# A change to a kernel

A Trainium2 kernel in Tile. Each change is traced through the code before it is run; then its result is given, and at the end why.

## The inputs

From the reference program:

~~~python
D_MODEL = 1024
BATCH = 1
SEQ = 256
DEPTH = 2
N_A_LAYERS = DEPTH // 2
N_B_LAYERS = DEPTH - N_A_LAYERS
HEAD_DIM = 64
A_HEADS = D_MODEL // (2 * HEAD_DIM)
A_VDIM = 2 * HEAD_DIM
A_QK_WIDTH = A_HEADS * 2 * HEAD_DIM
A_V_WIDTH = A_HEADS * A_VDIM
B_HEADS = D_MODEL // HEAD_DIM
B_WIDTH = B_HEADS * HEAD_DIM
FFN_HIDDEN = 256 * ((8 * D_MODEL // 3 + 255) // 256)
BLOCK_Q = 128
NUM_BUCKETS = 32
MAX_DISTANCE = 128
N_MOD = 9
EPS = 1e-6
DEPTH_2 = 1
N_MEM = 256
SC_WIDTH = D_MODEL
SC_KERNEL = 3
CF_WIDTH = D_MODEL
CF_KERNEL = 31
XA_HEADS = 4
XA_HEAD_DIM = D_MODEL // XA_HEADS
PEER_HEADS = 8
PEER_NKEYS = 128
PEER_TOPK = 16
PEER_QDIM = 256
PEER_HALF = PEER_QDIM // 2
PEER_EXPERTS = PEER_NKEYS * PEER_NKEYS
PEER_CHUNK = 128
IN_COLS = 3 * SC_WIDTH + 2 * CF_WIDTH + 2 * D_MODEL
_drawn_inputs = setup_inputs
def setup_inputs(seed=0):
    out = dict(first_inputs(seed))
    for name, value in second_inputs(seed + 1).items():
        if name != "x":
            out[name + "_2"] = value
    return out
def setup_inputs(seed=0):
    import zlib
    import numpy as np
    out = dict(_drawn_inputs(seed))
    spreads = {}
    factors = {'norm_g': 3.036,
     'a_lambda': 4.542,
     'a_subln_g': 3.97,
     'kv_ada_b': 3.365,
     'kv_norm_g': 4.913,
     'cf_b_pw1_2': 4.069,
     'cf_conv_b_2': 2.688,
     'cf_ln_g_2': 3.91,
     'cf_ln_b_2': 4.441,
     'cf_b_pw2_2': 3.095,
     'norm_xa_g_2': 8.0,
     'norm_mem_g_2': 7.204,
     'final_norm_g_2': 8.036,
     'norm_peer_g_2': 8.0,
     'peer_u_2': 2.673}
    for name, (base, spread) in spreads.items():
        noise = np.random.default_rng([zlib.crc32(name.encode()), seed]).standard_normal(out[name].shape)
        drawn = base * np.exp(spread * noise) if base else spread * noise
        out[name] = __import__('jax').numpy.asarray(drawn.astype(out[name].dtype))
    for name, factor in factors.items():
        out[name] = (out[name] * factor).astype(out[name].dtype)
    return out
~~~

## The kernel

This version passes the check below. Parts that the changes do not touch are left out, as marked.

~~~python
import math
from contextlib import ExitStack, nullcontext
import numpy as np
import concourse.bass as bass
import concourse.tile as tile
from concourse import mybir
from concourse._compat import with_exitstack
F32 = mybir.dt.float32
F32R = mybir.dt.float32r
BF16 = mybir.dt.bfloat16
U32 = mybir.dt.uint32
AF = mybir.ActivationFunctionType
ALU = mybir.AluOpType
PSUM = bass.MemoryType.PSUM
D = 1024
T = 256
# ... lines 17 to 22 stand in the diff
NB = 32
LAM0 = 0.8 - 0.6 * math.exp(-0.3 * 0)
VEC = {}
_n = 0
for _name, _cnt in (
    ("norm_g", 48), ("ada_b", 144), ("kv_ada_b", 16), ("kv_norm_g", 8), ("final_g", 8),
    ("norm_mix_g_2", 8), ("cf_b_pw1_2", 16), ("sc_conv_w_2", 24), ("cf_conv_w_2", 248),
    ("cf_conv_b_2", 8), ("cf_ln_g_2", 8), ("cf_ln_b_2", 8), ("cf_b_pw2_2", 8),
    ("norm_xa_g_2", 8), ("norm_mem_g_2", 8), ("norm_peer_g_2", 8), ("a_subln_g", 1),
# ... lines 32 to 42 left out
def forward(ctx: ExitStack, tc: tile.TileContext, io, out, tap=None):
    nc = tc.nc
    pe, act, dve, pool, sync = nc.tensor, nc.scalar, nc.vector, nc.gpsimd, nc.sync
    const = ctx.enter_context(tc.tile_pool(name="const", bufs=1))
    xp = ctx.enter_context(tc.tile_pool(name="xp", bufs=1))
    hp = ctx.enter_context(tc.tile_pool(name="hp", bufs=1))
    ps = ctx.enter_context(tc.tile_pool(name="ps", bufs=4, space=PSUM))
    wkp = [None]
    BANKS = {"mm": 3, "lg": 2, "pt": 1, "po": 2}
    def bank(tag, shape):
        return ps.tile(shape, F32, tag=tag, name=tag, bufs=BANKS[tag])
    def mm_bank(shape):
        return bank("mm", shape)
    def work(tag, shape, dt=F32, bufs=2, pool_=None):
        return (pool_ or wkp[0]).tile(shape, dt, tag=tag, name=tag, bufs=bufs)
# ... lines 58 to 65 stand in the diff
    def v(name, i=0, n=1):
        c = VEC[name][0] + i
        return vec[:, c:c + n]
    class Weights:
        def __init__(self, pool_, raw_bufs, bufs):
            self.p, self.rb, self.b = pool_, raw_bufs, bufs
            self.raw = None
        def pieces(self, src, n=2048, whole=()):
            raw = self.p.tile([128, 2048], F32, tag="raw", name="raw", bufs=self.rb)
            sync.dma_start(out=raw[:, :n], in_=src)
            o = 0
            while o < n:
                m = min(1024, n - o)
                yield (raw[:, o:o + m],) if o // 1024 in whole else self.split(raw[:, o:o + m], m)
                o += m
        def split(self, r, m):
            hi = self.p.tile([128, 1024], F32R, tag="whi", name="whi", bufs=self.b)
            lo = self.p.tile([128, 1024], F32R, tag="wlo", name="wlo", bufs=self.b)
            act.activation(hi[:, :m], r, AF.Copy)
# ... lines 85 to 90 stand in the diff
            while background:
                try:
                    next(background[0])
                    break
                except StopIteration:
                    background.pop(0)
    def tick():
        rate[1] += rate[0]
        while rate[1] >= 1.0:
            rate[1] -= 1.0
            step()
    def mm3(o, a, b, start, stop):
# ... lines 103 to 110 stand in the diff
        act.activation(pair_hi, src, func, **kw)
        dve.tensor_tensor(pair_lo, src, pair_hi, op=ALU.subtract)
    class Stat:
        def __init__(self, on_pe=False):
            self.ps = bank("po", [128, 2, 128])
# ... lines 116 to 148 stand in the diff
            r = work("rstd", [128, 2], bufs=3)
            dve.tensor_tensor(r, r1, r1, op=ALU.mult)
            dve.tensor_tensor(r, self.ps[:, :, 0], r, op=ALU.mult)
            act.activation(r, r, AF.Sqrt, scale=1.0 / D, bias=eps_c)
            dve.reciprocal(r, r)
            return r
    def along_row(r):
        o = bank("pt", [128, T])
        for t in range(2):
# ... lines 158 to 183 stand in the diff
        for k in range(KT):
# ... lines 185 to 203 stand in the diff
        it = W.pieces(src)
        for half in range(2):
            p = next(it)
# ... lines 207 to 213 stand in the diff
        tick()
    wsk = ExitStack()
    wp = wsk.enter_context(tc.tile_pool(name="wp", bufs=1))
    wkp[0] = wsk.enter_context(tc.tile_pool(name="wk", bufs=1))
    W = Weights(wp, 3, 4)
    xkv = wsk.enter_context(tc.tile_pool(name="xkv", bufs=1))
    xa_k = xkv.tile([128, KT, T], F32, name="xa_k")
    xa_v = xkv.tile([128, 2, D], F32, name="xa_v")
    first = ExitStack()
    adap = first.enter_context(tc.tile_pool(name="adap", bufs=1))
    msk = ExitStack()
    memp = msk.enter_context(tc.tile_pool(name="memp", bufs=1))
    memT = memp.tile([128, KT, T], F32, name="memT")
    for k in (0, 4):
# ... lines 228 to 239 stand in the diff
        acc = const.tile([128, KT], F32, name=f"acc_{name}")
        for c in range(4):
# ... lines 242 to 252 stand in the diff
        dve.tensor_tensor(m, acc, bias, op=ALU.add)
        kind = name[-3:-1]
        if kind == "sc":
            g = v("kv_norm_g", 0, 8) if name[0] == "k" else v(
                "norm_g", (int(name[0]) * 3 + int(name[-1]) - 1) * 8, 8)
            dve.scalar_tensor_tensor(m, m, 1.0, g, op0=ALU.add, op1=ALU.mult)
        elif kind == "gt" and name[-1] != "2":
# ... lines 260 to 262 left out
    def ada_all():
        parts = [f"{k}{n}" for n in (1, 2, 3) for k in ("sh", "sc", "gt")]
        for layer in range(2):
            if layer == 1:
                for i, nm in enumerate(("k_sh1", "k_sc1")):
                    yield from ada_part(io["kv_ada"], 4 * i, v("kv_ada_b", 8 * i, 8), nm)
            for i, nm in enumerate(parts):
                yield from ada_part(io[f"ada{layer}"], 4 * i, v("ada_b", 72 * layer + 8 * i, 8),
                                    f"{layer}_{nm}")
    ada = ada_all()
    background.append(ada)
    def mod(name):
        while name not in mods:
# ... lines 276 to 286 stand in the diff
    rm = st.rstd()
    rm_row = memp.tile([128, T], F32, name="rm_row")
# ... lines 289 to 295 stand in the diff
    msk.close()
    rate[0] = 0.73
# ... lines 298 to 315 stand in the diff
                    ou = fm_one(next(it), h)
                sg = work("sil", [128, T], bufs=2)
                act.activation(sg, og, AF.Silu)
                pr = work("pr", [128, T], bufs=2)
                dve.tensor_tensor(pr, sg, ou, op=ALU.mult)
                split_into(ghi[:, j, :], glo[:, j, :], pr)
# ... lines 322 to 327 stand in the diff
                    for p in W.pieces(src[c]):
                        for k in range(8):
                            yield blk(p, k)
                    tick()
            wb = stream()
            for n in range(KT):
# ... lines 334 to 350 stand in the diff
        rb = ap_.tile([32, 8], F32, name="rb")
        sync.dma_start(out=oh, in_=io["t5"])
        sync.dma_start(out=rb, in_=io["rel_bias"])
# ... lines 354 to 356 left out
        pf = bank("lg", [8, 384])
        pe.matmul(pf, rb, oh, start=True, stop=True)
        gneg = ap_.tile([8, 384], F32, tag="w", name="gneg", bufs=2)
        dve.scalar_tensor_tensor(gneg, pf, -1.0, mrow, op0=ALU.mult, op1=ALU.add)
        TF = ap_.tile([128, 8, 256], F32, tag="ohi", name="TF")
# ... lines 362 to 385 left out
        ohi = ap_.tile([128, 8, 256], F32R, tag="ohi", name="ohi")
        olo = ap_.tile([128, 8, 256], F32R, name="olo")
# ... lines 388 to 392 left out
        def a_q(n, o):
# ... lines 394 to 398 left out
        def a_k(n, o):
# ... lines 400 to 402 left out
        def a_head(hd, ss):
# ... lines 404 to 407 left out
            for m in range(2):
                lg = bank("lg", [128, 384])
                pe.matmul(lg[:, 0:128], qT[:, m, 0:128], kT[:, 0:128], start=True, stop=True)
                pe.matmul(lg[:, 128:384], qT[:, m, 128:256], kT, start=True, stop=True)
                for t, (a, b) in enumerate(((0, 128), (128, 384))):
                    c = 2 * m + t
                    dve.tensor_tensor_reduce(
                        out=e[:, m, a:b], in0=lg[:, a:b], in1=TB[:, hd, 128 - a if t == 0 else 0:256],
                        scale=1.0, scalar=BIG, op0=ALU.add, op1=ALU.min, accum_out=nmx[:, c:c + 1])
                    act.activation(e[:, m, a:b], e[:, m, a:b], AF.Exp, scale=-1.0,
                                   bias=nmx[:, c:c + 1], accum_out=s[:, c:c + 1])
# ... lines 419 to 426 left out
            pt = bank("pt", [128, 384])
# ... lines 428 to 436 left out
            o = ap_.tile([128, 2, 128], F32, tag="on", name="on", bufs=4)
            act.activation(o, po, AF.Copy)
            for t in range(2):
                jk = work("sq", [128, T], bufs=3)
                act.activation(jk[:, :128], o[:, t, :], AF.Square, accum_out=ss[:, (hd % 2) * 2 + t:(hd % 2) * 2 + t + 1])
            return o
        def a_out(hd, o, rr):
# ... lines 444 to 446 left out
            pt = bank("po", [128, 256])
            for t in range(2):
                pe.transpose(pt[:, t * 128:(t + 1) * 128], o[:, t, :], ident)
            act.activation(ohi[:, hd, :], pt, AF.Copy, scale=g08)
            dve.scalar_tensor_tensor(olo[:, hd, :], pt, g08, ohi[:, hd, :], op0=ALU.mult, op1=ALU.subtract)
        def a_v(c):
# ... lines 453 to 460 stand in the diff
                a_v(g + 1)
            ss = ap_.tile([128, 4], F32, tag="ss", name="ss", bufs=2)
            now = []
            for hd in (2 * g, 2 * g + 1):
                now.append((hd, a_head(hd, ss)))
                if late:
                    a_out(*late.pop(0))
            rr = ap_.tile([128, 4], F32, tag="rr", name="rr", bufs=2)
            act.activation(rr, ss, AF.Sqrt, scale=1.0 / 128, bias=eps_c)
            dve.reciprocal(rr, rr)
            late = [(hd, o, rr) for hd, o in now]
        for x in late:
# ... lines 473 to 485 stand in the diff
    bsk = ExitStack()
    bp = bsk.enter_context(tc.tile_pool(name="bp", bufs=1))
    kA = bp.tile([128, 16, T], F32, name="kA")
    vB = bp.tile([128, 2, D], F32, name="vB")
    FN = bp.tile([16, T], F32, name="FN")
    pool.memset(kA[64:128], 0.0)
# ... lines 492 to 498 stand in the diff
        fb = kp.tile([16, 1], F32, name="fb")
        sync.dma_start(out=fg, in_=io["fgate_w"])
        sync.dma_start(out=fb, in_=io["fgate_b"])
        split_into(fgh, fgl, fg)
# ... lines 503 to 512 stand in the diff
        act.activation(az, zb, AF.Abs)
        act.activation(az, az, AF.Exp, scale=-1.0)
        act.activation(az, az, AF.Ln, bias=1.0)
        dve.scalar_tensor_tensor(zb, zb, 0.0, az, op0=ALU.min, op1=ALU.subtract)
        lft = kp.tile([128, 2, 16], F32, name="lft")
        pl = bank("lg", [128, 2, 16])
        for t in range(2):
            pe.transpose(pl[:, t, :], zb[:, t * 128:(t + 1) * 128], ident[0:16, 0:16])
        dve.tensor_copy(lft, pl)
        pc = bank("lg", [16, T])
        pe.matmul(pc[:, 0:128], lft[:, 0, :], tri, start=True, stop=True)
        pe.matmul(pc[:, 128:256], lft[:, 0, :], ones, start=True, stop=False)
        pe.matmul(pc[:, 128:256], lft[:, 1, :], tri, start=False, stop=True)
        FT = kp.tile([16, T], F32, name="FT")
        dve.tensor_copy(FT, pc)
        dve.tensor_scalar(FN, pc, -1.0, None, op0=ALU.mult)
# ... lines 529 to 545 stand in the diff
        pool.memset(mask[:, 0:128], 0.0)
        dve.tensor_tensor(mask[:, 128:256], tri, ident, op=ALU.subtract)
        dve.tensor_scalar(mask[:, 128:256], mask[:, 128:256], BIG, None, op0=ALU.mult)
# ... lines 549 to 552 left out
        def b_q(n, o):
            for i in range(2):
                act.activation(qA[0:64, 2 * n + i, :], o[64 * i:64 * i + 64, :], AF.Copy, scale=-0.125)
        def b_pair(n):
            po = bank("po", [128, 2, 2, 128])
            o = ap_.tile([128, 2, 128], F32, tag="on", name="on", bufs=2)
            cols = slice(n * 128, n * 128 + 128)
            for i in range(2):
                hd = 2 * n + i
                lg = bank("lg", [128, 384])
# ... lines 563 to 567 left out
                for t, (a, b) in enumerate(((0, 128), (128, 384))):
# ... lines 569 to 571 left out
                    act.activation(e[:, a:b], e[:, a:b], AF.Exp, scale=-1.0, bias=nmx[:, t:t + 1],
                                   accum_out=s_[:, t:t + 1])
                dve.reciprocal(s_, s_)
                pt = bank("pt", [128, 384])
                for j in range(3):
                    pe.transpose(pt[:, j * 128:(j + 1) * 128], e[:, j * 128:(j + 1) * 128], ident)
                wT = ap_.tile([128, 384], F32, tag="wT", name="wT", bufs=2)
                act.activation(wT, pt, AF.Copy)
# ... lines 580 to 582 left out
                d = slice(i * 64, i * 64 + 64)
                for t in range(2):
                    dve.tensor_scalar(o[:, t, d], po[:, i, t, d], s_[:, t:t + 1], None, op0=ALU.mult)
            pt = bank("po", [128, 256])
            for t in range(2):
                pe.transpose(pt[:, t * 128:(t + 1) * 128], o[:, t, :], ident)
# ... lines 589 to 622 stand in the diff
        gsc = cp.tile([128, KT, T], F32, name="gsc")
        gcf = cp.tile([128, KT, T], F32, name="gcf")
        pool.memset(cf[:, :, 0:30], 0.0)
        pool.memset(scx[:, :, 0:2], 0.0)
        ready = [0]
        def conv_cf():
            for i in range(KT):
                while i >= ready[0]:
                    yield
                dve.tensor_scalar(cfc[:, i, :], cf[:, i, 0:T], v("cf_conv_w_2", i * 31), v("cf_conv_b_2", i),
                                  op0=ALU.mult, op1=ALU.add)
# ... lines 634 to 637 left out
        held = {}
        def cf_evac(n, o):
# ... lines 640 to 660 left out
        def scb_evac(i, o):
            t = cp.tile([128, T], F32, tag="sct", name="sct", bufs=2)
            dve.tensor_scalar(t, scx[:, i, 0:T], v("sc_conv_w_2", i * 3), None, op0=ALU.mult)
            for j in (1, 2):
                dve.scalar_tensor_tensor(t, scx[:, i, j:j + T], v("sc_conv_w_2", i * 3 + j), t,
                                         op0=ALU.mult, op1=ALU.add)
            dve.tensor_tensor(t, t, o, op=ALU.mult)
            split_into(yhi[:, i, :], ylo[:, i, :], t)
            step(4)
        def gate_evac(n, o):
            act.activation((gsc if n < 8 else gcf)[:, n % 8, :], o, AF.Sigmoid)
# ... lines 672 to 678 stand in the diff
        if tap:
            tap("x_first", xT)
        proj_fm(W, "w_scx", h, scx_evac, whole=(1,), h32=h32)
        proj_fm(W, "w_scb", h, scb_evac, whole=(1,), h32=h32)
        proj_fm(W, "w_gate", h, gate_evac, whole=(1,), h32=h32)
        def sc_out(n, o):
            dve.tensor_tensor(gsc[:, n, :], gsc[:, n, :], o, op=ALU.mult)
            step(4)
        proj_fm(W, "sc_w_out", (yhi, ylo), sc_out)
# ... lines 688 to 694 left out
        act.activation(mu, pm, AF.Copy, scale=1.0 / D)
        st = Stat(on_pe=True)
        for i in range(KT):
            dve.tensor_tensor(cfc[:, i, :], cfc[:, i, :], mu, op=ALU.subtract)
            st.add(cfc[:, i, :])
        r = along_row(st.rstd())
        chi = cp.tile([128, KT, T], F32R, tag="phi", name="chi", bufs=2)
        clo = cp.tile([128, KT, T], F32R, tag="plo", name="clo", bufs=2)
        for i in range(KT):
            t = work("nt", [128, T], bufs=3)
            dve.tensor_tensor(t, cfc[:, i, :], r, op=ALU.mult)
            act.activation(cfc[:, i, :], t, AF.Silu, scale=v("cf_ln_g_2", i), bias=v("cf_ln_b_2", i))
            split_into(chi[:, i, :], clo[:, i, :], cfc[:, i, :])
        mhi = cp.tile([128, KT, T], F32R, tag="phi", name="mhi", bufs=2)
        mlo = cp.tile([128, KT, T], F32R, tag="plo", name="mlo", bufs=2)
        def pw2(n, o):
# ... lines 711 to 722 stand in the diff
        qs = {}
        def x_q(n, o):
            t = ap_.tile([128, 256], F32, tag="qT", name="qT", bufs=4)
            act.activation(t, o, AF.Copy, scale=1.0 / 16)
            qs[n] = t
        def x_head(hd):
            lg = bank("lg", [128, 2, T])
            for t in range(2):
                for d in range(2):
                    pe.matmul(lg[:, t, :], qs[2 * hd + d][:, t * 128:(t + 1) * 128], xa_k[:, 2 * hd + d, :],
# ... lines 733 to 742 left out
            pt = bank("pt", [128, 2, T])
            for m in range(2):
                for t in range(2):
                    pe.transpose(pt[:, m, t * 128:(t + 1) * 128], e[:, t, m * 128:(m + 1) * 128], ident)
            wT = ap_.tile([128, 2, T], F32, tag="wT", name="wT", bufs=2)
            act.activation(wT, pt, AF.Copy)
            po = bank("po", [128, 2, T])
            for d in range(2):
                c = hd * 256 + d * 128
                for m in range(2):
                    pe.matmul(po[:, d, :], xa_v[:, m, c:c + 128], wT[:, m, :], start=(m == 0), stop=(m == 1))
# ... lines 754 to 766 stand in the diff
    with tc.tile_pool(name="pw", bufs=1) as pw, tc.tile_pool(name="pe0", bufs=1) as p0:
        W = Weights(pw, 2, 3)
        S0 = p0.tile([128, MID, T], F32, name="S0")
        sel3 = p0.tile([128, 3, T], F32, name="sel3")
        def experts_u(e0, e1, evac):
            for c in range(e0 // 2, e1 // 2):
# ... lines 773 to 778 stand in the diff
            tops = tk.tile([128, 2, 16, 16], F32, name="tops")
            topi = tk.tile([128, 2, 16, 16], U32, name="topi")
            todo = []
            def q_evac(n, o):
                q = tk.tile([128, T], F32, tag="pq", name="pq", bufs=2)
                act.activation(q, o, AF.Copy)
                pss = bank("lg", [128, 2, 128])
                for t in range(2):
# ... lines 787 to 793 stand in the diff
                dve.match_replace(out=src, in_to_replace=val[:, 0:8], in_values=src, imm_value=NEG)
                dve.max(out=val[:, 8:16], in_=src)
                dve.max_index(out=idx[:, 8:16], in_max=val[:, 8:16], in_values=src)
            def topk():
# ... lines 798 to 803 left out
                iot = iota[:, 0:16].unsqueeze(1).unsqueeze(1).to_broadcast([128, 8, 16, 16])
                for t in range(2):
                    tv = tops[:, t].rearrange("p (h w) k -> p h w k", w=2)
                    ca = tk.tile([128, 8, 112], F32, tag="ca", name="ca", bufs=1)
                    for a0, a1, nb, c0 in ((0, 4, 16, 0), (4, 16, 4, 64)):
                        sh = [128, 8, a1 - a0, nb]
# ... lines 810 to 831 left out
                    res = tk.tile([128, 3, 128], F32, tag="res", name="res", bufs=1)
                    tf = topf.rearrange("p (h w) k -> p h w k", w=2)
                    for which in range(2):
                        eq = tk.tile([128, 8, 16, 16], F32, tag="eq", name="eq", bufs=1)
                        sh = [128, 8, 16, 16]
# ... lines 837 to 843 left out
                    gt = res[:, 2, :].rearrange("p (a b) -> p a b", a=8)
                    dve.tensor_tensor(gt, fs, fs[:, :, 0:1].to_broadcast([128, 8, 16]), op=ALU.subtract)
                    act.activation(gt, gt, AF.Exp)
                    gs = tk.tile([128, 8], F32, tag="gs", name="gs", bufs=1)
                    dve.tensor_reduce(gs, gt, axis=mybir.AxisListType.X, op=ALU.add)
                    dve.reciprocal(gs, gs)
                    dve.tensor_tensor(gt, gt, gs.unsqueeze(2).to_broadcast([128, 8, 16]), op=ALU.mult)
                    yield
                    pt = bank("pt", [128, 3, 128])
                    for i in range(3):
                        pe.transpose(pt[:, i, :], res[:, i, :], ident)
                    act.activation(sel3[:, :, t * 128:(t + 1) * 128], pt, AF.Copy)
# ... lines 856 to 865 stand in the diff
            background.clear()
            if tap:
                tap("sel3", sel3)
        with tc.tile_pool(name="pe1", bufs=1) as p1:
            wkp[0] = p1
            S1 = p1.tile([128, NI - MID, T], F32, name="S1")
            def group(g, m):
                pg = bank("lg", [128, 4, 128])
                for j in range(4):
                    t = 4 * g + j
                    A = p1.tile([128, 128], F32, tag="va", name="ohA", bufs=4)
# ... lines 877 to 885 left out
                ts = slice(4 * g, 4 * g + 4)
# ... lines 887 to 893 left out
            done = [0]
            def evac1(i, o):
# ... lines 896 to 899 left out
                if tau > 0:
                    t = work("sil", [128, T], bufs=1)
                    act.activation(t[:, :tau], o[:, :tau], AF.Gelu)
                    dve.tensor_tensor(S1[:, k, :tau], S1[:, k, :tau], t[:, :tau], op=ALU.mult)
                if done[0] < 64:
                    group(done[0], i + 1)
                    done[0] += 1
            experts_u(MID, NI, evac1)
# ... lines 908 to 913 stand in the diff
                    e = 2 * c + i
                    a = S0[:, e, :] if e < MID else S1[:, e - MID, :]
                    for t in range(2):
                        ph = p1.tile([128, 128], F32R, tag="va", name="vph", bufs=4)
                        pl = p1.tile([128, 128], F32R, tag="vb", name="vpl", bufs=4)
                        split_into(ph, pl, a[:, t * 128:(t + 1) * 128])
                        st_, sp_ = e == 0, e == NI - 1
                        for lh, rh, s0, s1 in ((ph, p[0], st_, False), (ph, p[1], False, False), (pl, p[0], False, sp_)):
                            for d in range(2):
                                pe.matmul(acc[t][d], lh, rh[:, d * 512:(d + 1) * 512], start=s0, stop=s1)
# ... lines 924 to 944 stand in the diff
def _fm(w):
    n = w.shape[1]
    a = w.reshape(8, 128, n // 256, 2, 128).transpose(2, 1, 3, 0, 4)
# ... lines 948 to 1015 left out
def program(arrays):
    import concourse.bacc as bacc
    nc = bacc.Bacc("TRN2", target_bir_lowering=False, num_devices=1)
    io = {n: nc.dram_tensor(n, a.shape, mybir.dt.from_np(a.dtype), kind="ExternalInput").ap()
# ... lines 1020 to 1030 left out
~~~

## The check

Each version is built for the chip and then run in the instruction-level simulator with its race detector on. The run must end, and the outputs must be finite and agree with the reference within bounds. A version can fail by a data race, a semaphore race, a deadlock, NaN or inf, wrong values, a read of memory that it has not written, or a refusal by the build. The simulator fills memory that was never written with NaN and refuses most reads of bytes that still belong to an earlier tile. Tile gives a tile its slot at its first write; tiles of one tag take their slots in the order in which the code first writes them, while other ready work may be reordered; a deadlock over slots is found when the kernel is built.

## Change 1, to the kernel above

~~~diff
--- before.py
+++ after.py
@@ -17,6 +17,7 @@
 KT = 8
 FH = 2816
 FKT = FH // 128
+TE = T + 2
 EPS = 1e-6
 BIG = 1e30
 NEG = -3.0e38
@@ -58,8 +59,10 @@
     cst = const.tile([128, 4, 128], F32, name="cst")
     vec = const.tile([128, NVEC], F32, name="vec")
     xT = xp.tile([128, KT, T], F32, name="xT")
-    ones = const.tile([128, 128], F32, name="ones")
+    ones0 = const.tile([128, 256], F32, name="ones0")
+    ones = ones0[:, 0:128]
     eps_c = const.tile([128, 1], F32, name="eps_c")
+    dve.memset(ones0, 0.0)
     dve.memset(ones, 1.0)
     dve.memset(eps_c, EPS)
     ident, flip, tri, iota = (cst[:, i, :] for i in range(4))
@@ -85,6 +88,7 @@
             dve.tensor_tensor(lo[:, :m], r, hi[:, :m], op=ALU.subtract)
             return hi, lo
     background = []
+    gate = [None]
     rate = [1.0, 0.0]
     def step(n=1):
         for _ in range(n):
@@ -103,8 +107,8 @@
         pe.matmul(o, a[0], b[0], start=start, stop=False)
         pe.matmul(o, a[0], b[1], start=False, stop=False)
         pe.matmul(o, a[1], b[0], start=False, stop=stop)
-    def sl(pair, *idx):
-        return pair[0][idx], pair[1][idx]
+    def tok(h, k, a=0, b=T):
+        return h[0][:, k, a:b], h[1][:, k, a:b]
     def blk(piece, k, n=128):
         return piece[0][:, k * n:(k + 1) * n], piece[1][:, k * n:(k + 1) * n]
     def split_into(pair_hi, pair_lo, src, func=AF.Copy, **kw):
@@ -116,33 +120,29 @@
             self.acc = None
             self.k = 0
             self.on_pe = on_pe
-            if on_pe:
-                self.ps2 = bank("lg", [128, 2, 128])
+        def sum(self, sq, first, last_):
+            for t in range(2):
+                o, b = (self.ps, ones0) if first and t == 0 else (self.ps[:, t, :], ones)
+                pe.matmul(o, sq[:, t * 128:(t + 1) * 128], b, start=first and t == 0,
+                          stop=last_ and t == 1, skip_group_check=True)
         def add(self, ap, scale=1.0):
             sq = work("sq", [128, T], bufs=3)
             act.activation(sq, ap, AF.Square, scale=scale)
             self.k += 1
             if self.on_pe:
-                pe.matmul(self.ps[:, 0, :], sq[:, 0:128], ones, start=(self.k == 1), stop=(self.k == KT))
-                pe.matmul(self.ps2[:, 0, :], sq[:, 128:256], ones, start=(self.k == 1), stop=(self.k == KT))
+                self.sum(sq, self.k == 1, self.k == KT)
             elif self.k == KT:
-                for t in range(2):
-                    ts = slice(t * 128, t * 128 + 128)
-                    pe.matmul(self.ps[:, t, :], self.acc[:, ts], ones, start=True, stop=False)
-                    pe.matmul(self.ps[:, t, :], sq[:, ts], ones, start=False, stop=True)
+                self.sum(self.acc, True, False)
+                self.sum(sq, False, True)
             elif self.acc is None:
                 self.acc = sq
             else:
-                acc = work("sqa", [128, T], bufs=3)
+                acc = work("sqa", [128, T], bufs=2)
                 pool.tensor_tensor(acc, self.acc, sq, op=ALU.add)
                 self.acc = acc
         def rstd(self):
             r = work("rstd", [128, 2], bufs=3)
-            if self.on_pe:
-                act.activation(r[:, 0:1], self.ps[:, 0, 0:1], AF.Sqrt, scale=1.0 / D, bias=eps_c)
-                act.activation(r[:, 1:2], self.ps2[:, 0, 0:1], AF.Sqrt, scale=1.0 / D, bias=eps_c)
-            else:
-                act.activation(r, self.ps[:, :, 0], AF.Sqrt, scale=1.0 / D, bias=eps_c)
+            act.activation(r, self.ps[:, :, 0], AF.Sqrt, scale=1.0 / D, bias=eps_c)
             dve.reciprocal(r, r)
             return r
         def rstd_after(self, r1):
@@ -158,26 +158,59 @@
             pe.matmul(o[:, t * 128:(t + 1) * 128], r[:, t:t + 1].to_broadcast([128, 128]), ident,
                       start=True, stop=True)
         return o
-    def normed(src, r, a, b=None, pool_=None, tag="h", keep=None):
-        p_ = pool_ or hp
-        r = along_row(r)
-        hi = p_.tile([128, KT, T], F32R, tag=tag + "hi", name="hi")
-        lo = p_.tile([128, KT, T], F32R, tag=tag + "lo", name="lo")
-        for k in range(KT):
-            t = work("nt", [128, T], bufs=3) if keep is None else keep[:, k, :]
-            dve.scalar_tensor_tensor(t, src[:, k, :], a[:, k:k + 1], r, op0=ALU.mult, op1=ALU.mult)
-            if b is None:
-                split_into(hi[:, k, :], lo[:, k, :], t)
-            else:
-                act.activation(hi[:, k, :], t, AF.Identity, bias=b[:, k:k + 1])
-                dve.scalar_tensor_tensor(lo[:, k, :], t, b[:, k:k + 1], hi[:, k, :],
-                                         op0=ALU.add, op1=ALU.subtract)
-        return hi, lo
+    def h_tiles():
+        return (hp.tile([128, KT, TE], F32R, tag="hhi", name="hi"), hp.tile([128, KT, TE], F32R, tag="hlo", name="lo"))
+    class Norm:
+        def __init__(self, a, b=None, h=None):
+            self.a, self.b = a, b
+            self.h = h_tiles() if h is None else h
+            if b is not None and h is None:
+                hi, lo = (t[:, :, T:TE] for t in self.h)
+                bb = b.unsqueeze(2).to_broadcast([128, KT, 2])
+                act.activation(hi, bb, AF.Copy)
+                dve.tensor_tensor(lo, bb, hi, op=ALU.subtract)
+        def add(self, k):
+            hi, lo = tok(self.h, k)
+            act.activation(hi, xT[:, k, :], AF.Copy, scale=self.a[:, k:k + 1])
+            dve.scalar_tensor_tensor(lo, xT[:, k, :], self.a[:, k:k + 1], hi, op0=ALU.mult, op1=ALU.subtract)
+        def scaled_by(self, st, r=None):
+            self.row = along_row(st.rstd() if r is None else r)
+            self.row_s = const.tile([128, T], F32, tag="row", name="row", bufs=1)
+            act.activation(self.row_s, self.row, AF.Copy)
+            return self
+        def pair(self, p0, p1, keep=None):
+            n = T if self.b is None else TE
+            o = [bank(t, [128, n]) for t in ("mm", "lg")]
+            for k in range(KT):
+                for oo, pp in zip(o, (p0, p1)):
+                    mm3(oo, blk(pp, k), tok(self.h, k, 0, n), k == 0, k == KT - 1)
+            self.scale(keep)
+            res = []
+            for oo in o:
+                t = work("fin", [128, T], bufs=2)
+                dve.tensor_tensor(t, oo[:, :T], self.row_s, op=ALU.mult)
+                if self.b is not None:
+                    c = work("finb", [128, 1], bufs=2)
+                    dve.tensor_copy(c, oo[:, T:T + 1])
+                    dve.tensor_scalar(t, t, c, None, op0=ALU.add)
+                res.append(t)
+            return res
+        def scale(self, keep=None, r=None):
+            row = self.row if r is None else along_row(r)
+            for k in range(KT):
+                hi, lo = tok(self.h, k)
+                t = work("nt", [128, T], bufs=3) if keep is None else keep[:, k, :]
+                dve.scalar_tensor_tensor(t, xT[:, k, :], self.a[:, k:k + 1], row, op0=ALU.mult, op1=ALU.mult)
+                if self.b is None:
+                    split_into(hi, lo, t)
+                else:
+                    act.activation(hi, t, AF.Identity, bias=self.b[:, k:k + 1])
+                    gate[0] = dve.scalar_tensor_tensor(lo, t, self.b[:, k:k + 1], hi, op0=ALU.add, op1=ALU.subtract)
     def fm_pair(p0, p1, h):
         o = [mm_bank([128, T]), mm_bank([128, T])]
         for k in range(KT):
             for oo, pp in zip(o, (p0, p1)):
-                mm3(oo, blk(pp, k), sl(h, slice(None), k), k == 0, k == KT - 1)
+                mm3(oo, blk(pp, k), tok(h, k), k == 0, k == KT - 1)
         return o
     def fm_one(p, h, h32=None):
         o = mm_bank([128, T])
@@ -185,19 +218,21 @@
             if len(p) == 1:
                 pe.matmul(o, p[0][:, k * 128:(k + 1) * 128], h32[:, k, :], start=(k == 0), stop=(k == KT - 1))
                 continue
-            mm3(o, blk(p, k), sl(h, slice(None), k), k == 0, k == KT - 1)
+            mm3(o, blk(p, k), tok(h, k), k == 0, k == KT - 1)
         return o
-    def proj_fm(W, name, h, consume, c0=0, c1=None, first=False, whole=(), h32=None):
+    def proj_fm(W, name, h, consume, c0=0, c1=None, whole=(), h32=None, ahead=None, norm=None, wide=False):
         src = io[name]
         for c in range(c0, src.shape[0] if c1 is None else c1):
-            it = W.pieces(src[c], whole=whole if not (first and c == c0) else ())
-            if first and c == c0:
-                for i, o in enumerate(fm_pair(next(it), next(it), h)):
-                    consume(2 * c + i, o)
-                tick()
-                continue
-            for i, p in enumerate(it):
-                consume(2 * c + i, fm_one(p, h, h32))
+            late = (norm is not None) + (norm is not None or wide) if c == c0 else norm is not None and c == c0 + 1
+            it = iter(ahead) if ahead and c == c0 else W.pieces(src[c], whole=() if late else whole)
+            if norm is not None and c == c0:
+                o = norm.pair(next(it), next(it), keep=h32)
+            elif late:
+                o = fm_pair(next(it), next(it), h)
+            else:
+                o = (fm_one(p, h, h32) for p in it)
+            for i, oo in enumerate(o):
+                consume(2 * c + i, oo)
             tick()
     def proj_tm(W, src, h, dst, scale=None):
         o = [mm_bank([128, T]), mm_bank([128, T])]
@@ -207,7 +242,7 @@
             for kk in range(4):
                 k = half * 4 + kk
                 for t in range(2):
-                    mm3(o[t], sl(h, slice(None), k, slice(t * 128, t * 128 + 128)),
+                    mm3(o[t], tok(h, k, t * 128, t * 128 + 128),
                         blk(p, kk, 256), k == 0, k == KT - 1)
         for t in range(2):
             act.activation(dst[:, t, :], o[t], AF.Copy, scale=1.0 if scale is None else scale[:, t:t + 1])
@@ -228,12 +263,7 @@
         sync.dma_start(out=memT[:, k:k + 4, :], in_=io["memT"][:, k:k + 4, :])
         if k == 0:
             sync.dma_start(out=vec, in_=io["vec"])
-    sync.dma_start(out=cst, in_=io["cst"])
-    cb = adap.tile([128, D], F32, name="cb")
-    sync.dma_start(out=cb, in_=bass.AP(tensor=io["c"].tensor, offset=io["c"].offset, ap=[[0, 128], [1, D]]))
-    act.activation(cb, cb, AF.Silu)
     mods = {}
-    gate = [None]
     def after_gate():
         return tc.issue_after(gate[0].ins) if gate[0] is not None else nullcontext()
     def ada_part(src, chunk0, bias, name):
@@ -242,11 +272,10 @@
             raw = adap.tile([128, 2, D], F32, tag="araw", name="araw", bufs=2)
             sync.dma_start(out=raw, in_=src[chunk0 + c])
             for i in range(2):
-                junk = adap.tile([128, D], BF16, tag="junk", name="junk", bufs=1)
                 with after_gate():
-                  dve.tensor_tensor_reduce(
-                    out=junk, in0=raw[:, i, :], in1=cb, scale=1.0, scalar=0.0,
-                    op0=ALU.mult, op1=ALU.add, accum_out=acc[:, 2 * c + i:2 * c + i + 1])
+                    dve.tensor_tensor_reduce(
+                        out=raw[:, i, :], in0=raw[:, i, :], in1=cb, scale=1.0, scalar=0.0,
+                        op0=ALU.mult, op1=ALU.add, accum_out=acc[:, 2 * c + i:2 * c + i + 1])
             if c < 3:
                 yield
         m = const.tile([128, KT], F32, name=f"mod_{name}")
@@ -276,11 +305,16 @@
             next(ada)
         return mods[name]
     gm_ = v("norm_mem_g_2", 0, 8)
-    hm = (hp.tile([128, KT, T], F32R, tag="hhi", name="hi"), hp.tile([128, KT, T], F32R, tag="hlo", name="lo"))
+    hm = h_tiles()
     for k in range(KT):
-        act.activation(hm[0][:, k, :], memT[:, k, :], AF.Copy, scale=gm_[:, k:k + 1])
-        dve.scalar_tensor_tensor(hm[1][:, k, :], memT[:, k, :], gm_[:, k:k + 1], hm[0][:, k, :],
-                                 op0=ALU.mult, op1=ALU.subtract)
+        hi, lo = tok(hm, k)
+        act.activation(hi, memT[:, k, :], AF.Copy, scale=gm_[:, k:k + 1])
+        dve.scalar_tensor_tensor(lo, memT[:, k, :], gm_[:, k:k + 1], hi, op0=ALU.mult, op1=ALU.subtract)
+    ahead = list(W.pieces(io["w_xk"][0]))
+    sync.dma_start(out=cst, in_=io["cst"])
+    cb = adap.tile([128, D], F32, name="cb")
+    sync.dma_start(out=cb, in_=bass.AP(tensor=io["c"].tensor, offset=io["c"].offset, ap=[[0, 128], [1, D]]))
+    act.activation(cb, cb, AF.Silu)
     st = Stat()
     for k in range(KT):
         st.add(memT[:, k, :])
@@ -289,7 +323,7 @@
     act.activation(rm_row, along_row(rm), AF.Copy)
     def xa_k_evac(n, o):
         dve.tensor_tensor(xa_k[:, n, :], o, rm_row, op=ALU.mult)
-    proj_fm(W, "w_xk", hm, xa_k_evac, first=True)
+    proj_fm(W, "w_xk", hm, xa_k_evac, wide=True, ahead=ahead)
     sync.dma_start(out=xT, in_=io["xT"])
     for c in range(4):
         proj_tm(W, io["w_xv"][c], hm, xa_v[:, :, c * 256:(c + 1) * 256], scale=rm)
@@ -298,18 +332,21 @@
     st = Stat()
     for k in range(KT):
         st.add(xT[:, k, :])
-    last = [None]
-    def residual(n, o, s, st):
-        last[0] = dve.scalar_tensor_tensor(xT[:, n, :], o, s, xT[:, n, :], op0=ALU.mult, op1=ALU.add)
+    def residual(n, o, s, st, norm):
+        dve.scalar_tensor_tensor(xT[:, n, :], o, s, xT[:, n, :], op0=ALU.mult, op1=ALU.add)
         st.add(xT[:, n, :])
-    def ffn(f, h, gate, more=None):
+        norm.add(n)
+    def ffn(f, norm, gate, following, more=None, done=False):
         with tc.tile_pool(name="ff", bufs=1) as fp:
             ghi = fp.tile([128, FKT, T], F32R, name="ghi")
             glo = fp.tile([128, FKT, T], F32R, name="glo")
             src = io[f"ffn_in{f}"]
+            h = norm.h
             for j in range(FKT):
                 it = W.pieces(src[j])
-                if j == 0:
+                if j == 0 and not done:
+                    og, ou = norm.pair(next(it), next(it))
+                elif j < 2:
                     og, ou = fm_pair(next(it), next(it), h)
                 else:
                     og = fm_one(next(it), h)
@@ -322,6 +359,7 @@
                 tick()
             s = mod(gate)
             st = Stat()
+            nxt = following()
             src = io[f"ffn_out{f}"]
             def stream():
                 for c in range(src.shape[0]):
@@ -334,17 +372,20 @@
                 o = mm_bank([128, T])
                 for k in range(FKT):
                     mm3(o, next(wb), (ghi[:, k, :], glo[:, k, :]), k == 0, k == FKT - 1)
-                residual(n, o, s[:, n:n + 1], st)
+                residual(n, o, s[:, n:n + 1], st, nxt)
                 if more is not None:
                     more.add(xT[:, n, :], scale=v("final_g", n))
-        return st
-    h = normed(xT, st.rstd(), mod("0_sc1"), mod("0_sh1"))
-    st = ffn(0, h, "0_gt1")
+        return st, nxt
+    def norm_of(sc, sh):
+        return Norm(mod(sc), mod(sh))
+    norm = norm_of("0_sc1", "0_sh1")
+    norm.scale(r=st.rstd())
+    st, norm = ffn(0, norm, "0_gt1", lambda: norm_of("0_sc2", "0_sh2"), done=True)
     if tap:
         tap("x_ffn0", xT)
     rate[0] = 0.0
     with tc.tile_pool(name="aa", bufs=1) as ap_:
-        h = normed(xT, st.rstd(), mod("0_sc2"), mod("0_sh2"))
+        h = norm.scaled_by(st).h
         V = ap_.tile([128, 2, D], F32, name="V")
         TB = ap_.tile([128, 8, 256], F32, name="TB")
         oh = ap_.tile([32, 384], F32, tag="w", name="oh", bufs=2)
@@ -453,8 +494,8 @@
             proj_tm(W, io["a_v"][c], h, V[:, :, c * 256:(c + 1) * 256])
         late = []
         for g in range(4):
-            proj_fm(W, "a_q", h, a_q, g, g + 1, first=(g == 0))
-            proj_fm(W, "a_k", h, a_k, g, g + 1)
+            proj_fm(W, "a_q", h, a_q, g, g + 1, norm=norm if g == 0 else None)
+            proj_fm(W, "a_k", h, a_k, g, g + 1, wide=(g == 0))
             if g == 0:
                 a_v(0)
             if g < 3:
@@ -473,13 +514,12 @@
             a_out(*x)
         s = mod("0_gt2")
         st = Stat()
-        proj_fm(W, "a_w_o", (ohi, olo), lambda n, o: residual(n, o, s[:, n:n + 1], st))
+        norm = norm_of("0_sc3", "0_sh3")
+        proj_fm(W, "a_w_o", (ohi, olo), lambda n, o: residual(n, o, s[:, n:n + 1], st, norm))
     if tap:
         tap("x_attn0", xT)
-    h = normed(xT, st.rstd(), mod("0_sc3"), mod("0_sh3"))
     rate[0] = 0.61
-    gate[0] = last[0]
-    st = ffn(1, h, "0_gt3")
+    st, norm = ffn(1, norm.scaled_by(st), "0_gt3", lambda: norm_of("k_sc1", "k_sh1"))
     rate[0] = 0.0
     if tap:
         tap("x_l0", xT)
@@ -492,7 +532,7 @@
     pool.memset(kA[64:66], 1.0)
     r = st.rstd()
     with tc.tile_pool(name="kvp", bufs=1) as kp:
-        hk = normed(xT, r, mod("k_sc1"), mod("k_sh1"), pool_=kp, tag="k")
+        hk = norm.scaled_by(st, r).h
         fg = kp.tile([128, KT, 16], F32, name="fg")
         fgh = kp.tile([128, KT, 16], F32R, name="fgh")
         fgl = kp.tile([128, KT, 16], F32R, name="fgl")
@@ -503,10 +543,10 @@
         def k_evac(n, o):
             for i in range(2):
                 act.activation(kA[0:64, 2 * n + i, :], o[64 * i:64 * i + 64, :], AF.Copy)
-        proj_fm(W, "kv_k", hk, k_evac, first=True)
+        proj_fm(W, "kv_k", hk, k_evac, norm=norm)
         z = mm_bank([16, T])
         for k in range(KT):
-            mm3(z, (fgh[:, k, :], fgl[:, k, :]), sl(hk, slice(None), k), k == 0, k == KT - 1)
+            mm3(z, (fgh[:, k, :], fgl[:, k, :]), tok(hk, k), k == 0, k == KT - 1)
         zb = kp.tile([16, T], F32, name="zb")
         dve.tensor_scalar(zb, z, fb, None, op0=ALU.add)
         az = kp.tile([16, T], F32, name="az")
@@ -529,17 +569,16 @@
         sync.dma_start(out=kA[64:65, :, :], in_=FT)
         for c in range(4):
             proj_tm(W, io["kv_v"][c], hk, vB[:, :, c * 256:(c + 1) * 256])
-    kv_last = [dve.memset(eps_c, EPS)]
-    h = normed(xT, r, mod("1_sc1"), mod("1_sh1"))
+    norm = Norm(mod("1_sc1"), mod("1_sh1"), h=norm.h)
+    norm.scale(r=r)
     rate[0] = 0.73
-    gate[0] = kv_last[0]
-    st = ffn(2, h, "1_gt1")
+    st, norm = ffn(2, norm, "1_gt1", lambda: norm_of("1_sc2", "1_sh2"), done=True)
     rate[0] = 0.0
     if tap:
         tap("x_ffn2", xT)
         tap("FN", FN)
     with tc.tile_pool(name="ba", bufs=1) as ap_:
-        h = normed(xT, st.rstd(), mod("1_sc2"), mod("1_sh2"))
+        h = norm.scaled_by(st).h
         ohi = ap_.tile([128, KT, 256], F32R, name="bohi")
         olo = ap_.tile([128, KT, 256], F32R, name="bolo")
         mask = ap_.tile([128, 256], F32, name="mask")
@@ -589,34 +628,35 @@
             act.activation(ohi[:, n, :], pt, AF.Copy)
             dve.tensor_tensor(olo[:, n, :], pt, ohi[:, n, :], op=ALU.subtract)
         for g in range(4):
-            proj_fm(W, "b_w_q", h, b_q, g, g + 1, first=(g == 0))
+            proj_fm(W, "b_w_q", h, b_q, g, g + 1, norm=norm if g == 0 else None, wide=(g == 1))
             b_pair(2 * g)
             b_pair(2 * g + 1)
         s = mod("1_gt2")
         st = Stat()
-        proj_fm(W, "b_w_o", (ohi, olo), lambda n, o: residual(n, o, s[:, n:n + 1], st))
+        norm = norm_of("1_sc3", "1_sh3")
+        proj_fm(W, "b_w_o", (ohi, olo), lambda n, o: residual(n, o, s[:, n:n + 1], st, norm))
     bsk.close()
     if tap:
         tap("x_attn1", xT)
-    h = normed(xT, st.rstd(), mod("1_sc3"), mod("1_sh3"))
+    gfm = const.tile([128, KT], F32, name="gfm")
+    dve.tensor_tensor(gfm, v("final_g", 0, 8), v("norm_mix_g_2", 0, 8), op=ALU.mult)
     rate[0] = 0.5
-    gate[0] = last[0]
+    norm.scaled_by(st)
     st2 = Stat()
-    st = ffn(3, h, "1_gt3", more=st2)
+    st, norm = ffn(3, norm, "1_gt3", lambda: Norm(gfm), more=st2)
     rate[0] = 1.0
     first.close()
     background.clear()
     r1 = st.rstd()
     r12 = st2.rstd_after(r1)
     dve.tensor_tensor(r12, r12, r1, op=ALU.mult)
-    gfm = const.tile([128, KT], F32, name="gfm")
-    dve.tensor_tensor(gfm, v("final_g", 0, 8), v("norm_mix_g_2", 0, 8), op=ALU.mult)
-    def residual2(n, o, st):
+    def residual2(n, o, st, norm):
         dve.tensor_tensor(xT[:, n, :], o, xT[:, n, :], op=ALU.add)
         st.add(xT[:, n, :])
+        norm.add(n)
     with tc.tile_pool(name="cv", bufs=1) as cp:
         h32 = cp.tile([128, KT, T], F32, name="h32")
-        h = normed(xT, r12, gfm, keep=h32)
+        h = norm.scaled_by(st, r12).h
         cf = cp.tile([128, KT, 288], F32, name="cf")
         cfc = cp.tile([128, KT, T], F32, name="cfc")
         scx = cp.tile([128, KT, 258], F32, name="scx")
@@ -672,7 +712,7 @@
             step(4)
         conv = conv_cf()
         background.append(conv)
-        proj_fm(W, "w_cf", h, cf_evac, first=True)
+        proj_fm(W, "w_cf", h, cf_evac, norm=norm, h32=h32)
         row = along_row(r1)
         for k in range(KT):
             dve.scalar_tensor_tensor(xT[:, k, :], xT[:, k, :], v("final_g", k), row, op0=ALU.mult, op1=ALU.mult)
@@ -711,12 +751,13 @@
             dve.scalar_tensor_tensor(gcf[:, n, :], o, v("cf_b_pw2_2", n), gcf[:, n, :], op0=ALU.add, op1=ALU.mult)
             dve.tensor_tensor(gcf[:, n, :], gcf[:, n, :], gsc[:, n, :], op=ALU.add)
             split_into(mhi[:, n, :], mlo[:, n, :], gcf[:, n, :])
-        proj_fm(W, "cf_w_pw2", (chi, clo), pw2, first=True)
+        proj_fm(W, "cf_w_pw2", (chi, clo), pw2, wide=True)
         st = Stat()
-        proj_fm(W, "w_mix_out", (mhi, mlo), lambda n, o: residual2(n, o, st), first=True)
+        norm = Norm(v("norm_xa_g_2", 0, 8))
+        proj_fm(W, "w_mix_out", (mhi, mlo), lambda n, o: residual2(n, o, st, norm), wide=True)
     if tap:
         tap("x_conv", xT)
-    h = normed(xT, st.rstd(), v("norm_xa_g_2", 0, 8))
+    h = norm.scaled_by(st).h
     with tc.tile_pool(name="xa", bufs=1) as ap_:
         ohi = ap_.tile([128, KT, 256], F32R, name="xohi")
         olo = ap_.tile([128, KT, 256], F32R, name="xolo")
@@ -754,13 +795,14 @@
             act.activation(ohi[:, 2 * hd:2 * hd + 2, :], po, AF.Copy)
             dve.tensor_tensor(olo[:, 2 * hd:2 * hd + 2, :], po, ohi[:, 2 * hd:2 * hd + 2, :], op=ALU.subtract)
         for g in range(4):
-            proj_fm(W, "w_q_2", h, x_q, g, g + 1, first=(g == 0))
+            proj_fm(W, "w_q_2", h, x_q, g, g + 1, norm=norm if g == 0 else None, wide=(g == 1))
             x_head(g)
         st = Stat()
-        proj_fm(W, "w_xo", (ohi, olo), lambda n, o: residual2(n, o, st))
+        norm = Norm(v("norm_peer_g_2", 0, 8))
+        proj_fm(W, "w_xo", (ohi, olo), lambda n, o: residual2(n, o, st, norm))
     if tap:
         tap("x_xa", xT)
-    h = normed(xT, st.rstd(), v("norm_peer_g_2", 0, 8))
+    h = norm.scaled_by(st).h
     wsk.close()
     NI = 128
     MID = 64
@@ -773,6 +815,7 @@
                 for i, p in enumerate(W.pieces(io["peer_u"][c])):
                     evac(2 * c + i, fm_one(p, h))
         with tc.tile_pool(name="tk", bufs=1) as tk:
+            wkp[0] = tk
             sk = tk.tile([128, 2, 128], F32, name="sk")
             sync.dma_start(out=sk, in_=io["subkeys"])
             SC = tk.tile([128, 2, 16, 128], F32, name="SC")
@@ -787,7 +830,7 @@
                     pe.matmul(pss[:, t, :], q[:, t * 128:(t + 1) * 128], sk[:, n % 2, :], start=True, stop=True)
                 act.activation(SC[:, :, n, :], pss, AF.Copy)
                 todo.append(n)
-                step(4)
+                step(1)
             def top16(src, val, idx):
                 dve.max(out=val[:, 0:8], in_=src)
                 dve.max_index(out=idx[:, 0:8], in_max=val[:, 0:8], in_values=src)
@@ -856,10 +899,10 @@
                     yield
             tkg = topk()
             background.append(tkg)
-            proj_fm(W, "w_peer_q", h, q_evac, first=True)
+            proj_fm(W, "w_peer_q", h, q_evac, norm=norm)
             def evac0(i, o):
                 act.activation(S0[:, i, :], o, AF.Gelu)
-                step(2)
+                step(1)
             experts_u(0, MID, evac0)
             for _ in tkg:
                 pass
@@ -908,6 +951,13 @@
             while done[0] < 64:
                 group(done[0], NI)
                 done[0] += 1
+            xtok = hp.tile([128, 2, D], F32, tag="hhi", name="xtok")
+            for t in range(2):
+                for d in range(2):
+                    px = bank("pt", [128, 512])
+                    for k in range(4):
+                        pe.transpose(px[:, k * 128:(k + 1) * 128], xT[:, d * 4 + k, t * 128:(t + 1) * 128], ident)
+                    act.activation(xtok[:, t, d * 512:(d + 1) * 512], px, AF.Copy)
             acc = [[bank(n, [128, 512]) for _ in range(2)] for n in ("mm", "lg")]
             for c in range(NI // 2):
                 for i, p in enumerate(W.pieces(io["peer_v"][c])):
@@ -924,21 +974,22 @@
             fin = W.p.tile([128, 2048], F32, tag="raw", name="fin", bufs=2)[:, :D]
             fg_ = io["final_norm_g_2"]
             sync.dma_start(out=fin, in_=bass.AP(tensor=fg_.tensor, offset=fg_.offset, ap=[[0, 128], [1, D]]))
-            ss = p1.tile([128, 2], F32, name="fss")
+            act.preload_act_table(AF.Sqrt)
             for t in range(2):
                 y = W.p.tile([128, D], F32, tag=("whi", "wlo")[t], name="y", bufs=3)
+                s2 = p1.tile([128, 4], F32, tag="s2", name="s2", bufs=2)
+                jk = W.p.tile([128, 2048], F32, tag="raw", name="jk", bufs=2)
                 for d in range(2):
-                    px = bank("pt", [128, 512])
-                    for k in range(4):
-                        pe.transpose(px[:, k * 128:(k + 1) * 128], xT[:, d * 4 + k, t * 128:(t + 1) * 128], ident)
-                    act.activation(y[:, d * 512:(d + 1) * 512], px, AF.Copy)
-                    dve.tensor_tensor(y[:, d * 512:(d + 1) * 512], y[:, d * 512:(d + 1) * 512], acc[t][d], op=ALU.add)
-                jk = W.p.tile([128, 2048], F32, tag="raw", name="jk", bufs=2)
-                act.activation(jk[:, :D], y, AF.Square, accum_out=ss[:, t:t + 1])
-                act.activation(ss[:, t:t + 1], ss[:, t:t + 1], AF.Sqrt, scale=1.0 / D, bias=eps_c)
-                dve.reciprocal(ss[:, t:t + 1], ss[:, t:t + 1])
-                dve.scalar_tensor_tensor(y, y, ss[:, t:t + 1], fin, op0=ALU.mult, op1=ALU.mult)
-                sync.dma_start(out=out[t * 128:(t + 1) * 128, :], in_=y)
+                    c = slice(d * 512, d * 512 + 512)
+                    dve.tensor_tensor(y[:, c], xtok[:, t, c], acc[t][d], op=ALU.add)
+                    act.activation(jk[:, c], y[:, c], AF.Square, accum_out=s2[:, d:d + 1])
+                dve.tensor_tensor(s2[:, 2:3], s2[:, 0:1], s2[:, 1:2], op=ALU.add)
+                act.activation(s2[:, 3:4], s2[:, 2:3], AF.Sqrt, scale=1.0 / D, bias=eps_c)
+                dve.reciprocal(s2[:, 3:4], s2[:, 3:4])
+                for d in range(2):
+                    c = slice(d * 512, d * 512 + 512)
+                    dve.scalar_tensor_tensor(y[:, c], y[:, c], s2[:, 3:4], fin[:, c], op0=ALU.mult, op1=ALU.mult)
+                    (sync, act)[d].dma_start(out=out[t * 128:(t + 1) * 128, c], in_=y[:, c])
 def _cols(a):
     a = np.asarray(a)
     return np.ascontiguousarray(a.reshape(-1, 128).T)
~~~

### Trace

**1. Hunks in order.**
- Constants: `TE = 258`; `ones0` [128,256], with `ones` as its left half.
- `gate` is defined earlier; `sl` becomes `tok`.
- `Stat`: one "po" bank through `sum`; the on_pe "lg" bank goes; tag "sqa" goes from bufs=3 to bufs=2.
- `normed` becomes `Norm`: hp tags "hhi"/"hlo" widen to 258 columns; new const tag "row", new work tags "fin" and "finb".
- `proj_fm`: `norm`, `wide`, `ahead` replace `first`.
- ada: `junk` goes and the reduce writes into `raw`; the `cst`, `cb` loads come later.
- `ffn`, `residual`, `residual2` build the next `Norm` while x is updated.
- kv drops its own h tiles; `gfm` moves up; h32 is filled in `pair`.
- Peer part: `wkp[0] = tk`, smaller steps.
- Tail: `xtok` in "hhi"; the final norm works in halves, with stores on two queues.

**2. ones0 and the first statistics matmul.** `dve.memset(ones0, 0.0)` then `dve.memset(ones, 1.0)` give 128 ones, then 128 zeros; Tile tracks the overlap. At k=1 of an on_pe Stat, t=0 takes `(self.ps, ones0)` with start: 256 fp32 columns, 1 KiB, one bank. Columns 0-127 get the sums and 128-255 get zero. Then t=1 adds into the right half with start False. Does a second start wipe the left half? The Trainium skill's PSUM page says a starting matmul clears the written-bits of the whole bank in its quadrants. Only one start is issued, and it writes all 256 columns, so later adds accumulate. In the other branch `self.sum(self.acc, True, False)` has the single start and `self.sum(sq, False, True)` the last stop. The values are right.

**3. Slots of tag "sqa".** The lines are:
`sq = work("sq", [128, T], bufs=3)`
`acc = work("sqa", [128, T], bufs=2)`
`pool.tensor_tensor(acc, self.acc, sq, op=ALU.add)`
`self.acc = acc`
A single Stat at its second add reads its first sq and writes sqa#0. The third add reads sqa#0 and writes sqa#1. The fourth reads sqa#1 and writes sqa#2 into the slot of sqa#0, whose last reader was the third add. Two slots serve one chain. Do two chains ever run together?

**4. Two chains.** They do: `st2 = Stat()` followed by `ffn(3, norm, "1_gt3", lambda: Norm(gfm), more=st2)`. Inside ffn, `st = Stat()` is made, and for each n `residual(...)` calls `st.add(xT[:, n, :])`, after which `more.add(xT[:, n, :], scale=v("final_g", n))` runs. Both use `wkp[0]`, the wk pool, so both share the tag. Neither is on_pe, so seven adds in each keep the accumulator on the pool engine.
- n=0: each takes one "sq" as its acc; no sqa.
- n=1: st writes sqa#0 from its two squares; st2 writes sqa#1. Both slots are full.
- n=2: st must write sqa#2. Its input is sqa#0, so sqa#0 cannot be released until this very add has run. sqa#1 is read next by st2's n=2 add, which writes sqa#3.

Could sqa#3 go first? Tiles of one tag are first written in code order, so sqa#2 precedes sqa#3. Even in the other order sqa#3 would find no slot, since sqa#0 waits for the add that writes sqa#2. Neither slot can be freed: the add needs a slot that only its own completion, or a later add, releases.

**5. Is there an escape?** Does a release wait for all accessors? The Tile description makes a release depend on every accessor of its tile, so the reading add is included. Could the shorter branch be taken at n=2? `elif self.k == KT` needs k=8, and `self.k` is 3 there. Could `self.acc` still be an sq tile? `self.acc = acc` replaced it at n=1. The old bufs=3 gave sqa#2 a third slot; afterwards #0 was free for #3. So the removed slot was needed, and this closes as a cycle.

**6. Norm.pair.** With b, n=258: `hi, lo = (t[:, :, T:TE] ...)` writes the two extra columns before any read. Columns 0-255 come from eight `norm.add(n)` calls. The result is `oo[:, :T]` times row plus column 256, which is W·(x·a)·r + W·b. The bank holds 1032 bytes, under 2 KiB. `self.scale` then rewrites h after the matmuls that read it; Tile orders this write after those reads. `Norm(..., h=norm.h)` in layer 1 never calls pair (`done=True`), so missing bias columns do no harm.

**7. The held "pt" row.** `scaled_by` fills the one "pt" bank, which `scale` in pair reads last. In "ba", "xa" and the peer part no printed pt write stands before the pair. In "aa" lines 362-385 are left out, so nothing is claimed there. `row_s` is a copy of the row in the const pool.

**8. proj_fm cases.** With norm, c0 gives pair and c0+1 gives fm_pair; `wide` gives fm_pair; all take two-element pieces, since `whole` becomes () there. For `w_xk`, `ahead` holds two split pieces, within four whi slots. Indices 2c+i stay as before.

**9. Gate and ada.** `gate[0]` is set to an already traced DVE instruction, and `issue_after` adds an edge only to later ones, so it points forward. The parameter `gate` in ffn shadows the list only for `mod(gate)`. The in-place reduce reads and writes the same elements on VectorE.

**10. Tail.** `xtok` takes 8192 bytes in an 8256-byte slot, after the last expert matmul reads h. `s2` columns 0 and 1 are written by `accum_out`, 2 and 3 before their reads. The halves of y go out on two queues to disjoint columns.

**11. Space.** h grows 64 bytes per tag, row is 1 KiB, ones0 adds 512 bytes, fin 2 KiB; sqa gives 1 KiB back and junk 2 KiB. The conv total needs unseen lines and cannot be formed.

**12. Weighing.** The cycle of steps 4 and 5 holds on every schedule and needs only printed lines. Refusal for lack of space is merely possible. The forecast is a deadlock over the two "sqa" slots in the fourth ffn at n=2, found when the kernel is built.

Verdict before the run: it deadlocks (chance of passing: 4 in 100).

### Result

The version deadlocked.

~~~text
DeadlockException: Deadlock detected!
Tile sqa_12709 (needed by I-12710, InstTensorTensor from kernel.py::141) is waiting for a slot of tag 'sqa' (without tag= or offset=, a tile's tag is its name) of pool 'wk' (bufs=2); all of that tag's slots are held by sqa_12615, sqa_12621.
Tile sq_12801 (needed by I-12802, InstActivation from kernel.py::130) is waiting for a slot of tag 'sq' (without tag= or offset=, a tile's tag is its name) of pool 'wk' (bufs=3); all of that tag's slots are held by sq_12707, sq_12713, sq_12795.
Tile whi_13439 (needed by I-13441, InstActivation from kernel.py::87) is waiting for a slot of tag 'whi' (without tag= or offset=, a tile's tag is its name) of pool 'wp' (bufs=4); all of that tag's slots are held by whi_13303, whi_13307, whi_13371, whi_13400.
Tile raw_13641 (needed by I-13642, InstDMACopy from kernel.py::78) is waiting for a slot of tag 'raw' (without tag= or offset=, a tile's tag is its name) of pool 'wp' (bufs=3); all of that tag's slots are held by raw_13437, raw_13505, raw_13573.
If the tiles on a line above must be live at the same time, raise bufs= for their tag or give some of them another tag.
  line 1079, in kernel: nc = program(arrays)
  line 1073, in program: with tile.TileContext(nc) as tc:
~~~

## Trying a fix

Step 4 found this: sqa_12709, wanted by I-12710 (line 141), is its sqa#2; sqa_12615 and sqa_12621 are its sqa#0 and sqa#1, filling bufs=2. The sq, whi and raw lines are likely only the queue behind it. One live accumulator per chain needs no third slot.

~~~diff
--- before.py
+++ after.py
@@ -138,5 +138,5 @@
                 self.acc = sq
             else:
-                acc = work("sqa", [128, T], bufs=2)
+                acc = work("sqa", [128, T], bufs=2) if self.k == 2 else self.acc
                 pool.tensor_tensor(acc, self.acc, sq, op=ALU.add)
                 self.acc = acc
~~~

Each chain now takes one "sqa" tile at its second add and updates it in place, so the two chains of the fourth ffn hold exactly the two slots until their closing matmuls. The in-place add reads and writes the same elements and needs no extra SBUF, unlike a return to bufs=3. What remains is a fault hidden behind the build's stop: the "pt" row over left-out lines. A pass is likely. Chance of passing: 83 in 100.

The patched version passed the check.

The run confirms that the build finds slots for both chains and that the outputs agree; the patched version was not run on a chip. The patch cures the fault and keeps the change's `bufs=2`. Each add already waited for the previous one of its chain, so updating in place adds no ordering within a chain.

## Why change 1 failed

The deciding rule is slot counting: first writes of a tag go in code order, and a slot is released only after every accessor of its tile. An add that writes a new tile from the previous one therefore needs a slot beyond the live accumulators. Before the change, `bufs=3` protected the two interleaved chains by supplying it.

On a chip. The build stops while the instructions are being ordered, so no program exists and nothing reaches a chip.

The trace in hindsight. The forecast of a deadlock was right, and steps 4 and 5 decided it.

Step 4 miscounts in passing: "seven adds in each keep the accumulator on the pool engine". The first call only does `self.acc = sq` and the eighth goes to the matmuls, so there are six pool additions per chain. The cycle does not depend on it.

Steps 7 and 11 left doubts over the `pt` bank before the pair in "aa" and over the conv space total, both resting on left-out lines. The patched version settles them: it changes neither a tile's size nor a tag's `bufs`, and it builds and passes.

To carry over. When a change lowers `bufs` of an accumulator tag whose add writes a new tile from the previous one, count the chains that run interleaved on that tag and add one slot for the tile being written, or update each chain's tile in place.
